# A change to a kernel

A Trainium2 kernel in Tile. Each change is traced through the code before it is run; then its result is given, and at the end why.

## The inputs

From the reference program:

~~~python
D_MODEL = 1024
BATCH = 1
SEQ = 2048
DEPTH = 1
HEAD_DIM = 64
A_HEADS = D_MODEL // 128
B_HEADS = D_MODEL // 256
C_HEADS = D_MODEL // 256
A_DIM = A_HEADS * HEAD_DIM
B_DIM = B_HEADS * HEAD_DIM
C_DIM = C_HEADS * HEAD_DIM
D_MIX = A_DIM + B_DIM + C_DIM
IN_SPLITS = (A_DIM, A_DIM, A_DIM, A_HEADS, 2 * B_DIM, B_DIM, B_HEADS, B_HEADS, B_DIM, C_DIM, C_DIM, C_DIM, C_DIM)
IN_WIDTH = 3 * A_DIM + A_HEADS + 4 * B_DIM + 2 * B_HEADS + 4 * C_DIM
Q_BLOCK = 128
MLSTM_CHUNK = 64
HGRN_CHUNK = 16
MLSTM_CONV = 4
FFN_CONV = 3
D_FF = ((8 * D_MODEL // 3 + 255) // 256) * 256
EPS = 1e-6
kernel_name = "hymba_fox_mlstm_hgrn2_trunk"
_drawn_inputs = setup_inputs
def setup_inputs(seed: int = 0) -> dict:
    key = jax.random.key(seed)
    ks = jax.random.split(key, 16)
    f32 = jnp.float32
    nrm = lambda k, shape, s: jax.random.normal(k, shape, f32) * s
    gate_offsets = jnp.concatenate([
        jnp.zeros((3 * A_DIM,), f32), jnp.linspace(1.0, 4.0, A_HEADS, dtype=f32),
        jnp.zeros((3 * B_DIM + B_HEADS,), f32), jnp.linspace(3.0, 6.0, B_HEADS, dtype=f32),
        jnp.zeros((B_DIM + 4 * C_DIM,), f32)])
    return {
        "x": nrm(ks[0], (BATCH, SEQ, D_MODEL), 1.0),
        "lb_logits": nrm(ks[1], (DEPTH, C_DIM), 0.5),
        "norm_mix_g": 1.0 + nrm(ks[2], (DEPTH, D_MODEL), 0.02),
        "w_in": nrm(ks[3], (DEPTH, D_MODEL, IN_WIDTH), D_MODEL ** -0.5),
        "b_in": nrm(ks[4], (DEPTH, IN_WIDTH), 0.02) + gate_offsets,
        "a_q_g": 1.0 + nrm(ks[5], (DEPTH, HEAD_DIM), 0.02),
        "a_k_g": 1.0 + nrm(ks[6], (DEPTH, HEAD_DIM), 0.02),
        "b_conv_w": nrm(ks[7], (DEPTH, MLSTM_CONV, 2 * B_DIM), MLSTM_CONV ** -0.5),
        "out_g": 1.0 + nrm(ks[8], (DEPTH, D_MIX), 0.02),
        "w_out": nrm(ks[9], (DEPTH, D_MIX, D_MODEL), D_MIX ** -0.5),
        "norm_ffn_g": 1.0 + nrm(ks[10], (DEPTH, D_MODEL), 0.02),
        "w_up": nrm(ks[11], (DEPTH, D_MODEL, 2 * D_FF), D_MODEL ** -0.5),
        "ffn_conv_w": nrm(ks[12], (DEPTH, FFN_CONV, 2 * D_FF), FFN_CONV ** -0.5),
        "ffn_conv_b": nrm(ks[13], (DEPTH, 2 * D_FF), 0.02),
        "w_down": nrm(ks[14], (DEPTH, D_FF, D_MODEL), D_FF ** -0.5),
    }
def setup_inputs(seed=0):
    import zlib
    import numpy as np
    out = dict(_drawn_inputs(seed))
    spreads = {}
    factors = {'a_q_g': 5.271, 'a_k_g': 5.204, 'out_g': 4.353, 'norm_ffn_g': 4.767, 'ffn_conv_b': 4.729}
    for name, (base, spread) in spreads.items():
        noise = np.random.default_rng([zlib.crc32(name.encode()), seed]).standard_normal(out[name].shape)
        drawn = base * np.exp(spread * noise) if base else spread * noise
        out[name] = __import__('jax').numpy.asarray(drawn.astype(out[name].dtype))
    for name, factor in factors.items():
        out[name] = (out[name] * factor).astype(out[name].dtype)
    return out
~~~

## The kernel

This version passes the check below. Parts that the changes do not touch are left out, as marked.

~~~python
from contextlib import ExitStack
import numpy as np
import concourse.bass as bass
import concourse.tile as tile
from concourse import mybir
from concourse._compat import with_exitstack
F32 = mybir.dt.float32
F32R = mybir.dt.float32r
BF16 = mybir.dt.bfloat16
U8 = mybir.dt.uint8
I32 = mybir.dt.int32
AF = mybir.ActivationFunctionType
ALU = mybir.AluOpType
AX = mybir.AxisListType
PSUM = bass.MemoryType.PSUM
DRAM = bass.MemoryType.DRAM
P = 128
T = 2048
D = 1024
DT = D // P
HD = 64
AH = 8
BH = 4
CH = 4
DFF = 2816
NP = DFF // P
BLK = 512
NBLK = T // BLK
# ... lines 29 to 37 stand in the diff
    "bo ci cg bv b0 b1 c0 c1 k0 k1 q0 q1 v0 v1",
    "bo ci cg bv b0 b1 c0 c1 v1 v0 k0 q0 k1 q1",
)
OFF_AQ, OFF_AK, OFF_AV, OFF_AF = 0, 512, 1024, 1536
OFF_BQK, OFF_BV, OFF_BI, OFF_BF, OFF_BO = 1544, 2056, 2312, 2316, 2320
OFF_CQ, OFF_CF, OFF_CI, OFF_CG = 2576, 2832, 3088, 3344
def shape_consts():
    i = np.arange(P)
    ident = np.eye(P, dtype=np.float32)
    mnat = np.where(i[None, :] > i[:, None], np.float32(NEG), np.float32(0)).astype(np.float32)
    mtr = np.where(i[None, :] < i[:, None], np.float32(NEG), np.float32(0)).astype(np.float32)
# ... lines 49 to 51 left out
    while h < P:
        m = (s // (2 * h) == t // (2 * h)) & ((s // h) % 2 == 0)
        masks.append(m[:, (i // h) % 2 == 1])
# ... lines 55 to 58 left out
    for h in range(BH):
        sel8[h::BH, h] = 1.0
        sel2[h, h // 2, (h % 2) * HD : (h % 2 + 1) * HD] = 1.0
    return {
        "ident": ident,
        "mnat": mnat,
        "mtr": mtr,
# ... lines 66 to 68 left out
    }
class K:
    def __init__(self, ctx, tc, a, out):
        self.ctx, self.tc, self.nc, self.a, self.out = ctx, tc, tc.nc, a, out
        self.n = 0
        self.ready = {}
    def nm(self, s):
        self.n += 1
        return f"{s}_{self.n}"
    def t(self, pool, shape, dt=F32, tag=None, bufs=None):
# ... lines 79 to 84 stand in the diff
    h = k.t(pool, shp, tag=tag + "h")
    u = k.t(pool, shp, tag=tag + "u")
    nc.vector.tensor_scalar(out=ms, in0=ss, scalar1=1.0 / n, scalar2=EPS * epsf, op0=ALU.mult, op1=ALU.add)
    nc.vector.tensor_scalar(out=h, in0=ss, scalar1=-0.5 / n, scalar2=-0.5 * EPS * epsf, op0=ALU.mult, op1=ALU.add)
    nc.vector.tensor_scalar(
# ... lines 90 to 101 stand in the diff
    xn = k.t(pool, [P, D], tag="xn")
    nc.scalar.activation(xn, x, AF.Square, accum_out=ss)
    rstd = k.t(pool, [P, 1], tag="nrs")
    rms_scale(k, pool, rstd, ss, D, 1.0, "n")
    nc.vector.scalar_tensor_tensor(xn, x, rstd, gb, op0=ALU.mult, op1=ALU.mult)
    to_T(k, psum, ptag, xn, hi, lo, tok)
def norms_to_T(k, pool, psum, ptag, xs, gb, hi, lo, tok):
    nc = k.nc
    n = len(xs)
    ss = k.t(pool, [P, 4], tag="nss")[:, 0:n]
    for i, x in enumerate(xs):
        t = tok + i * P
        nc.scalar.activation(
            lo[:, :, t : t + P], x.rearrange("p (a t) -> p a t", t=P), AF.Square, accum_out=ss[:, i : i + 1]
        )
    rstd = k.t(pool, [P, 4], tag="nrs")[:, 0:n]
    rms_scale(k, pool, rstd, ss, D, 1.0, f"n{n}")
    for i, x in enumerate(xs):
        nc.vector.scalar_tensor_tensor(x, x, rstd[:, i : i + 1], gb, op0=ALU.mult, op1=ALU.mult)
        to_T(k, psum, ptag, x, hi, lo, tok + i * P)
def to_T(k, psum, ptag, xn, hi, lo, tok):
    nc = k.nc
    for q in range(2):
        ps = k.t(psum, [P, 4, P], tag=ptag, bufs=2)
        for j in range(4):
            dt = 4 * q + j
            nc.tensor.transpose(ps[:, j, :], xn[:, dt * P : (dt + 1) * P], k.ident)
        h = hi[:, 4 * q : 4 * q + 4, tok : tok + P]
        nc.scalar.activation(h, ps, AF.Copy)
        nc.vector.tensor_tensor(lo[:, 4 * q : 4 * q + 4, tok : tok + P], ps, h.bitcast(F32), op=ALU.subtract)
def load_split(k, wp, src, tag="w", n=2):
    nc = k.nc
    width = src.shape[1]
    hi = k.t(wp, [P, DT, width], F32R, tag=tag + "hi")
    lo = k.t(wp, [P, DT, width], F32R, tag=tag + "lo")
    for q in range(0, DT, n):
        raw = k.t(wp, [P, n, width], tag=tag + "raw")
        nc.sync.dma_start(raw, src[q * P : (q + n) * P, :].rearrange("(dt p) c -> p dt c", p=P))
        h = hi[:, q : q + n, :]
        nc.scalar.activation(h, raw, AF.Copy)
        nc.gpsimd.tensor_tensor(lo[:, q : q + n, :], raw, h.bitcast(F32), op=ALU.subtract)
    return hi, lo
def mm3(nc, out, lhs, rhs, n, lsl, rsl):
    for i in range(n):
        for j, (a, b) in enumerate(((0, 0), (0, 1), (1, 0))):
            nc.tensor.matmul(out, lsl(lhs[a], i), rsl(rhs[b], i), start=(i == 0 and j == 0), stop=(i == n - 1 and j == 2))
def z_norm(k, hf, b, pz, psum, xbufs):
    hi = k.t(pz, [P, DT, BLK], F32R, tag="hhi")
    lo = k.t(pz, [P, DT, BLK], F32R, tag="hlo")
    n = 1 if hf == b == 0 else sum(bufs for _, _, bufs in xbufs)
    for t in range(0, 4, n):
        xs = []
        for tt in range(t, t + n):
            t0 = hf * HALF + b * BLK + tt * P
            xp, tag, bufs = xbufs[tt % len(xbufs)]
            x = k.t(xp, [P, D], tag=tag, bufs=bufs)
            k.nc.sync.dma_start(x, k.a["x"][0, t0 : t0 + P, :])
            if t0 == 0:
                k.nc.sync.dma_start(k.gmix, k.a["norm_mix_g"][0:1, :].broadcast_to([P, D]))
            xs.append(x)
        norms_to_T(k, pz, psum, "t", xs, k.gmix, hi, lo, t * P)
    return hi, lo
def z_groups(k, hf, pz, wp, psum, xbufs):
    nc = k.nc
    hts = [z_norm(k, hf, 0, pz, psum, xbufs[0])]
    yield
    w_in, b_in = k.a["w_in"][0], k.a["b_in"][0]
    def nat_mm(ps, w, b, tt):
        mm3(nc, ps, hts[b], w, DT, lambda x, i: x[:, i, tt * P : (tt + 1) * P], lambda x, i: x[:, i, :])
    def ct_group(off, dst, r0, c):
        w = load_split(k, wp, w_in[:, off : off + 256], n=4)
        for b in range(2):
            for ct in range(2):
                ps = k.t(psum, [P, BLK], tag="w")
                mm3(nc, ps, w, hts[b], DT, lambda x, i: x[:, i, ct * P : (ct + 1) * P], lambda x, i: x[:, i, :])
                st = k.t(pz, [P, BLK], tag="z", bufs=3)
                nc.scalar.activation(st, ps, AF.Identity, bias=k.col[:, c + ct : c + ct + 1])
                t0 = hf * HALF + b * BLK
                nc.scalar.dma_start(dst[r0 + ct * P : r0 + (ct + 1) * P, t0 : t0 + BLK], st)
                yield ct == 1
    def nat_group(off, kind, g):
# ... lines 183 to 187 left out
        for b in range(2):
# ... lines 189 to 191 left out
            for tp in range(2):
                t0 = hf * HALF + b * BLK + tp * 2 * P
# ... lines 194 to 220 left out
                elif kind[0] == "v":
                    z4 = z.rearrange("p tt (h d) -> p tt h d", d=HD)
                    for tt in range(2):
# ... lines 224 to 226 left out
                        nc.scalar.activation(v[:, :, 0:64], z4[:, tt], AF.Copy)
                        nc.gpsimd.tensor_tensor(
                            v[:, :, 65:129], z4[:, tt], v[:, :, 0:64].bitcast(F32), op=ALU.subtract
                        )
                        nc.sync.dma_start(
                            k.s_v[t0 + tt * P : t0 + (tt + 1) * P, 4 * g : 4 * g + 4, :], v.bitcast(F32)
                        )
                else:
                    if tp == 0:
                        zs, ss = [], k.t(pz, [P, 16], tag="ss")
                    zs.append((z, qk_squares(k, pz, z, ss[:, 8 * tp : 8 * tp + 8]), t0))
                    if tp == 1:
                        qk_norm_T(k, pz, psum, zs, ss, kind, g)
                if gated and tp == 1:
                    pr = k.t(psum, [36, BLK], tag="w")
                    for tt in range(4):
                        nc.tensor.transpose(pr[:, tt * P : (tt + 1) * P], pg[:, tt, :], k.ident)
                    (gates_a if kind == "va" else gates_b)(k, pz, pr, hf * 2 + b)
                yield tp == 1
    groups = {
# ... lines 247 to 252 left out
        "c0": ct_group(OFF_CQ, k.s_c, 0, 4),
# ... lines 254 to 256 left out
        "q0": nat_group(OFF_AQ, "q", 0),
# ... lines 258 to 261 left out
    order = ORDER[hf].split()
    order = order[:2] * 2 + [g for g in order[2:-2] for _ in range(2)] + order[-2:] * 2
    for n, i in enumerate(order):
        if n == 2:
            hts.append(z_norm(k, hf, 1, pz, psum, xbufs[1]))
        for end in groups[i]:
            if end:
                k.ready[i] = k.ready.get(i, 0) + 1
            yield
            if end:
                break
def qk_squares(k, pz, z, ss):
    nc = k.nc
    hi = k.t(pz, [P, 2, 2 * P], F32R, tag="h", bufs=3)
    sq = hi.bitcast(F32).rearrange("p c (a d) -> p (c a) d", d=HD)
    nc.scalar.activation(sq, z.rearrange("p tt (h d) -> p (tt h) d", d=HD), AF.Square)
    nc.vector.tensor_reduce(ss, sq, axis=AX.X, op=ALU.add)
    return hi
def qk_norm_T(k, pz, psum, zs, ss, kind, g):
    nc = k.nc
    rstd = k.t(pz, [P, 16], tag="rstd")
    rms_scale(k, pz, rstd, ss, HD, 1.0, "h")
    gcol = k.gq if kind == "q" else k.gk
    dhi, dlo = (k.s_qh, k.s_ql) if kind == "q" else (k.s_kh, k.s_kl)
    for n, (z, hi, t0) in enumerate(zs):
        z8 = z.rearrange("p tt (h d) -> p (tt h) d", d=HD)
        r8 = rstd[:, 8 * n : 8 * n + 8].unsqueeze(2).broadcast_to([P, 8, HD])
        nc.gpsimd.tensor_tensor(z8, z8, r8, op=ALU.mult)
        ps = k.t(psum, [P, 2, 2 * P], tag="t", bufs=2)
        for c in range(2):
            for tt in range(2):
                nc.tensor.transpose(
                    ps[:, c, tt * P : (tt + 1) * P],
                    z[:, tt, c * P : (c + 1) * P],
                    k.ident,
                )
        lo = k.t(pz, [P, 2, 2 * P], F32R, tag="l", bufs=2)
# ... lines 299 to 305 stand in the diff
    nc = k.nc
    n = z.shape[0]
    nc.vector.scalar_tensor_tensor(lf, z, -1.0, z, op0=ALU.mult, op1=ALU.max)
    nc.scalar.activation(lf, lf, AF.Tanh, scale=0.5)
    nc.scalar.activation(lf, lf, AF.Ln, scale=0.5, bias=k.half[0:n])
    nc.vector.scalar_tensor_tensor(lf, z, 0.0, lf, op0=ALU.min, op1=ALU.add)
def gates_a(k, pz, pr, blk):
    nc = k.nc
    A = slice(0, AH)
# ... lines 315 to 317 left out
    nc.scalar.activation(z[A], pr[A], AF.Copy)
# ... lines 319 to 322 left out
    nc.vector.scalar_tensor_tensor(fl[A], cs[A], -1.0, fc[A].bitcast(F32), op0=ALU.mult, op1=ALU.subtract)
    bs = slice(blk * BLK, (blk + 1) * BLK)
    nc.sync.dma_start(k.s_fc[:, 0, bs], fc[A].bitcast(F32))
    nc.sync.dma_start(k.s_fc[:, 1, bs], fl[A].bitcast(F32))
def gates_b(k, pz, pr, blk):
    nc = k.nc
    G, F = slice(0, 4), slice(32, 36)
# ... lines 330 to 334 left out
    nc.scalar.activation(z[0:36], pr[0:36], AF.Copy)
# ... lines 336 to 339 left out
    nc.vector.tensor_tensor(aa[G], z[G], bb[G], op=ALU.subtract)
# ... lines 341 to 353 left out
    rows = g(4)
    ah, al, mh, ml = rows.bitcast(F32R)[G], z.bitcast(F32R)[F], lf.bitcast(F32R)[F], bb.bitcast(F32R)[F]
    nc.vector.tensor_copy(ah, aa[G])
    nc.vector.tensor_tensor(al, aa[G], rows[G], op=ALU.subtract)
    w = lf
    nc.vector.tensor_tensor(ch4(w)[G], mp[G].unsqueeze(2).broadcast_to([4, 4, P]), mm4[G], op=ALU.subtract)
    nc.scalar.activation(rows[32:36], w[G], AF.Exp)
    nc.vector.tensor_tensor(aa4[G], aa4[G], mm4[G, :, P - 1 : P].broadcast_to([4, 4, P]), op=ALU.subtract)
    nc.scalar.activation(rows[64:68], aa[G], AF.Exp)
    nc.vector.tensor_tensor(bb[G], bb[G], mm[G], op=ALU.add)
    nc.scalar.activation(rows[96:100], bb[G], AF.Exp, scale=-1.0)
    nc.vector.tensor_copy(mm[F], mm[G])
    nc.vector.tensor_copy(mh, mm[F])
    nc.vector.tensor_tensor(ml, mm[F], lf[F], op=ALU.subtract)
    for i, x in enumerate((rows[G], z[F], lf[F], bb[F], rows[32:36], rows[64:68], rows[96:100])):
        nc.sync.dma_start(k.s_rows[blk, 4 * i : 4 * i + 4], x)
def phase_b(k, blk, pb, psum):
    nc = k.nc
    t0 = blk * BLK
    qk = k.t(pb, [P, 4, BLK], tag="b_qk")
    for ct in range(4):
# ... lines 375 to 385 left out
        nc.scalar.activation(th, y, AF.Tanh, scale=0.5)
# ... lines 387 to 396 left out
    rows = k.t(pb, [72, BLK], F32R, tag="rows")
# ... lines 398 to 401 left out
    pt = k.t(psum, [P, 4, 12], tag="b")
# ... lines 403 to 433 left out
        nc.tensor.matmul(pe, k.identb, k.mtr.unsqueeze(1).broadcast_to([P, 4, P]), start=False, stop=True)
# ... lines 435 to 439 left out
        ps = [k.t(psum, [P, 2, P], tag="b") for _ in range(2)]
# ... lines 441 to 493 left out
    sq = qk[:, 2:4, :].rearrange("p a (n d) -> p (a n) d", d=HD)
    nc.sync.dma_start(gate, k.s_n[t0 : t0 + BLK, 256:512].rearrange("(tt p) c -> p tt c", p=P))
    nc.scalar.activation(gate, gate, AF.Tanh, scale=0.5)
# ... lines 497 to 499 left out
    num = nd16[:, :, 0:64]
    finish_heads(k, pb, num, r, gate, 1.0, t0, 512, sq, sq)
def finish_heads(k, pb, num, r, gate, epsf, t0, col, sq, out):
    nc = k.nc
    nc.scalar.activation(sq, num, AF.Square)
    ss = k.t(pb, [P, 16], tag="f_ss")
    nc.vector.tensor_reduce(ss, sq, axis=AX.X, op=ALU.add)
    if r is not None:
        nc.vector.tensor_tensor(ss, ss, r, op=ALU.mult)
        nc.vector.tensor_tensor(ss, ss, r, op=ALU.mult)
# ... lines 510 to 513 left out
    nc.vector.tensor_tensor(out, num, s.unsqueeze(2).broadcast_to([P, 16, HD]), op=ALU.mult)
# ... lines 515 to 519 left out
def phase_c(k, blk, pb, psum):
    nc = k.nc
    t0 = blk * BLK
# ... lines 523 to 525 left out
    for j in range(2):
# ... lines 527 to 530 left out
        nc.scalar.activation(th, th, AF.Tanh, scale=0.5)
# ... lines 532 to 540 left out
        nc.scalar.activation(qt, zq, AF.Tanh, scale=0.5)
        q = k.q2
        att = k.t(pb, [P, 4, 2, P], tag="att")
# ... lines 544 to 565 left out
        yield
        for (r, i), eng in zip(heads, engs):
            eng.tensor_tensor(q[r, :, i, :], q[r, :, i, :], chunks(tot[r]), op=ALU.mult)
        h, lv = 1, 0
        while h < P:
# ... lines 571 to 573 left out
            rk = slice(0, P - h if h >= 32 else P)
            ps = k.t(psum, [P, 8, HD], tag="b")
# ... lines 576 to 583 left out
            nc.vector.copy_predicated(
                second(att[rk].rearrange("p c i t -> p (c i) t")),
                k.cmask[rk, lv, :].rearrange("p (n h) -> p n h", h=h).unsqueeze(1).broadcast_to([rk.stop, 8, nb, h]),
                ps[rk].rearrange("p m (n h) -> p m n h", h=h),
            )
            yield
            t4 = tot.rearrange("p (c n two) -> p c n two", c=4, two=2)
            k4 = kk.rearrange("p (c n two h) -> p c n two h", c=4, two=2, h=h)[:, :, :, 0, :]
            for (r, i), eng in zip(heads, engs):
                q4 = second(q[r, :, i, :])
                eng.tensor_tensor(q4, q4, t4[r, :, :, 0:1].broadcast_to([HD, 4, nb, h]), op=ALU.mult)
            engs[2].tensor_tensor(k4, k4, t4[:, :, :, 1:2].broadcast_to([P, 4, nb, h]), op=ALU.mult)
# ... lines 596 to 601 left out
        for c in range(4):
            yield
            cs = slice(c * P, (c + 1) * P)
            po = k.t(psum, [P, 2, HD], tag="b")
            for i in range(2):
                vh = v[:, c, (2 * j + i) * HD : (2 * j + i + 1) * HD]
                nc.tensor.matmul(po[:, i, :], att[:, c, i, :], vh, start=True, stop=False)
                nc.tensor.matmul(po[:, i, :], q[:, c, i, :], k.cstate[:, j, :], start=False, stop=True)
            nc.scalar.activation(oc[:, c, j], po, AF.Copy)
            pk = k.t(psum, [P, P], tag="b")
            nc.tensor.transpose(pk, kk[:, cs], k.ident)
            kn = k.t(pb, [P, P], tag="c_kn")
            nc.scalar.activation(kn, pk, AF.Copy)
            pu = k.t(psum, [P, P], tag="b")
            nc.tensor.matmul(pu, kn, v[:, c, j * P : (j + 1) * P], start=True, stop=True)
            for i in range(2):
                r = slice(i * HD, (i + 1) * HD)
                nc.vector.scalar_tensor_tensor(
# ... lines 620 to 622 left out
                    pu[r, i * HD : (i + 1) * HD],
                    op0=ALU.mult,
                    op1=ALU.add,
                )
    gate = k.t(pb, [P, 4, 256], tag="p4", bufs=2)
    for c in range(0, 4, 2):
        gz = k.t(pb, [P, 2, 256], tag="ld", bufs=2)
        gc = gate[:, c : c + 2, :]
        nc.sync.dma_start(gz, k.s_n[t0 + c * P : t0 + (c + 2) * P, 768:1024].rearrange("(tt p) c -> p tt c", p=P))
        nc.scalar.activation(gc, gz, AF.Tanh, scale=0.5)
        nc.vector.scalar_tensor_tensor(gc, gc, 1.0, gz, op0=ALU.add, op1=ALU.mult)
    nc.gpsimd.tensor_tensor(gate, gate, k.gbc[:, 256:512].unsqueeze(1).broadcast_to([P, 4, 256]), op=ALU.mult)
# ... lines 635 to 648 stand in the diff
    ld(KB[64:68], k.s_one[6:10])
    ld(KB[68:70], k.s_fc[h])
    ld(QA[0:64], k.s_qh[r])
    ld(QA[64:128], k.s_ql[r])
# ... lines 653 to 689 stand in the diff
    d = max(j - 4 * qb, 0)
# ... lines 691 to 787 stand in the diff
    order = [8 * hf + 4 * s + c for hf in range(2) for c in range(4) for s in range(2)]
    x2s = {}
    def load(i):
        y = k.t(py, [P, D], tag="yin", bufs=1)
        nc.sync.dma_start(y, k.s_y[i * P : (i + 1) * P, :])
        yh = k.t(py, [P, DT, P], F32R, tag="yh")
        yl = k.t(py, [P, DT, P], F32R, tag="yl")
        for q in range(2):
            ps = k.t(pst[q], [P, 4, P], tag="ty", bufs=1)
            for j in range(4):
                ct = 4 * q + j
                nc.tensor.transpose(ps[:, j, :], y[:, ct * P : (ct + 1) * P], k.ident)
            qs = slice(4 * q, 4 * q + 4)
            nc.scalar.activation(yh[:, qs, :], ps, AF.Copy)
            nc.vector.tensor_tensor(yl[:, qs, :], ps, yh[:, qs, :].bitcast(F32), op=ALU.subtract)
        return yh, yl
    def norm(i):
        hf, s, c = i // 8, i // 4 % 2, slice(i % 4 * P, (i % 4 + 1) * P)
        x = x2s.pop(i)
        ss = k.t(po, [P, 1], tag="nss")
        xn = k.t(po, [P, D], tag="xn", bufs=1)
        nc.scalar.activation(xn, x, AF.Square, accum_out=ss)
        rstd = k.t(po, [P, 1], tag="nrs")
        rms_scale(k, po, rstd, ss, D, 1.0, "n")
        nc.vector.scalar_tensor_tensor(xn, x, rstd, k.gffn, op0=ALU.mult, op1=ALU.mult)
        for q in range(2):
            ps = k.t(psn, [P, 4, P], tag="tn", bufs=2)
            for j in range(4):
                dt = 4 * q + j
                nc.tensor.transpose(ps[:, j, :], xn[:, dt * P : (dt + 1) * P], k.ident)
            pc = k.t(po, [P, 4, P], tag="pc", bufs=2)
            nc.scalar.activation(pc, ps, AF.Copy)
            nc.sync.dma_start(k.s_h[hf, q, s, :, :, c], pc)
        nc.sync.dma_start(k.s_x2[i * P : (i + 1) * P, :], x)
    y = load(order[0])
    for n, i in enumerate(order):
        x2 = x2s[i] = k.t(po, [P, D], tag="x2", bufs=2)
        nc.sync.dma_start(x2, a["x"][0, i * P : (i + 1) * P, :])
        ynext = load(order[n + 1]) if n + 1 < len(order) else None
        for m in range(2):
            ps = k.t(psw[n % 2], [P, BLK], tag="w", bufs=2)
            ns = slice(m * BLK, (m + 1) * BLK)
# ... lines 830 to 837 left out
def h_tiles(k, fx, names):
    for n in names.split():
        k.hp[n] = tuple(fx.tile([P, 4, BLK], F32R, tag=n + x, name=n + x) for x in "hl")
def h_split(k, n, dt, x, eng):
    h, lo = k.hp[n]
    k.nc.scalar.activation(h[:, dt, :], x, AF.Copy)
    eng.tensor_tensor(lo[:, dt, :], x, h[:, dt, :].bitcast(F32), op=ALU.subtract)
def h_unit(k, hf, part, dt):
# ... lines 846 to 848 left out
    def raw(q, s):
# ... lines 850 to 852 left out
    def sub(x, y):
        t = tmp()
        nc.vector.tensor_tensor(t, x, y, op=ALU.subtract)
        return t
    r12, r22 = raw(0, 1), raw(1, 1)
# ... lines 858 to 875 left out
def up_first(k):
    nc = k.nc
    raws = {}
    for n, q, ct in (("a11", 0, 0), ("a12", 1, 0), ("a22", 1, NP)):
        t = raws[n] = k.t(k.hpool, [P, 4, P], tag="w")
        src = k.a["w_up"][0][q * BLK : (q + 1) * BLK, ct * P : (ct + 1) * P]
# ... lines 882 to 890 left out
def up_blocks(k, fw, p, names):
    nc = k.nc
    def raw(q, ct):
        t = k.t(fw, [P, 4, P], tag="w")
        src = k.a["w_up"][0][q * BLK : (q + 1) * BLK, ct * P : (ct + 1) * P]
# ... lines 896 to 919 left out
    def product(ps, w, n, start=True):
# ... lines 921 to 935 left out
        nc.scalar.activation(u, ps, AF.Identity, scale=cw(2), bias=cw(3))
# ... lines 937 to 945 left out
    held = None
# ... lines 947 to 1012 left out
def ffn_down(k, hf, fw):
    nc = k.nc
    first = {}
# ... lines 1016 to 1019 left out
    def load_g(n, j):
        h, lo = (k.t(fw, [P, BLK], F32R, tag="w") for _ in range(2))
        raw = lo.bitcast(F32)
        nc.sync.dma_start(raw, k.s_g[hf, n, j])
        return raw, h, lo
    def load_w(n, j):
        h, lo = (k.t(fw, [P, BLK], F32R, tag="w") for _ in range(2))
        if n < 4:
            raw = lo.bitcast(F32)
            nc.sync.dma_start(raw, k.s_w[n, j])
        else:
            raw = k.t(fw, [P, BLK], tag="w")
# ... lines 1032 to 1037 left out
    steps = [(n, j) for n in range(7) for j in range(nj)]
    raws, ready = {}, {}
    def loads(i):
        n, j = steps[i]
        raws[i] = load_g(prods[n][0], j), load_w(prods[n][1], j)
# ... lines 1043 to 1068 left out
    def tt(o, x, y, op=ALU.add):
        nc.vector.tensor_tensor(o, x, y, op=op)
    st = {}
# ... lines 1072 to 1088 left out
    def store(n, i):
        if n in where:
            nc.sync.dma_start(quarter(out_at, *where[n])[:, i, :], st["x1" if n == 1 else "x"][i])
    side = {}
# ... lines 1093 to 1095 left out
        side[65] = lambda: up_first(k)
    later = {}
    tail = 3 if hf == 1 else 1
    with k.tc.manual_schedule():
# ... lines 1100 to 1103 left out
        tiles = {}
        for i, (n, j) in enumerate(steps):
# ... lines 1106 to 1115 left out
            if i in later:
                first = later.pop(i)() or first
# ... lines 1118 to 1139 left out
def tile_trunk(tc, a, out):
    with ExitStack() as ctx:
        _trunk(ctx, tc, a, out)
def merge(main, side, rate):
    due = 0.0
    for _ in main:
        due += rate()
        while due >= 1.0:
            due -= 1.0
            if next(side, False) is False:
                due = 0.0
                break
def _trunk(ctx, tc, a, out):
    nc = tc.nc
    k = K(ctx, tc, a, out)
    def pool(stack, name, bufs, **kw):
        if kw.get("space") is not DRAM:
            kw["reuse_waits"] = "tile"
        return stack.enter_context(tc.tile_pool(name=name, bufs=bufs, **kw))
    dp = pool(ctx, "scratch", 1, space=DRAM)
    for name, shape in (
# ... lines 1161 to 1164 left out
        ("s_v", [T, AH, 130]),
        ("s_fc", [AH, 2, T]),
# ... lines 1167 to 1175 left out
        ("s_y", [T, 1024]),
# ... lines 1177 to 1179 left out
    k.ident = cp.tile([P, P], F32, tag="ident", name="ident")
    nc.scalar.dma_start(k.ident, a["ident"])
# ... lines 1182 to 1184 left out
    pool(ctx, "pad", 1, side="right").tile([P, 8], F32, tag="padr", name="padr")
    with ExitStack() as ms:
        cm = pool(ms, "cmix", 1)
        def mconst(name, shape, dt=F32, src=None):
            t = cm.tile(list(shape), dt, tag=name, name=name)
            if src is not None:
                nc.sync.dma_start(t, src)
            return t
        bc = ExitStack()
        pb = pool(bc, "bc", 1, side="right")
        psb = pool(bc, "psb", 3, space=PSUM, side="right")
        k.q2 = pb.tile([P, 4, 2, P], F32, tag="q2", name="q2")
        nc.gpsimd.memset(k.q2, 0.0)
        with ExitStack() as zs:
            pz = pool(zs, "z", 2)
            wp = pool(zs, "w", 2)
            psw = pool(zs, "psw", 3, space=PSUM)
            k.gmix = pz.tile([P, D], F32, tag="gmix", name="gmix", bufs=1)
            xb, xw = ((pb, "v", 2), (pb, "p4", 2)), ((wp, "wraw", 2),)
            z = z_groups(k, 0, pz, wp, psw, (xb, xb))
            next(z)
            pz.tile([P, 24], F32, tag="padz", name="padz", bufs=1)
            state(k, mconst)
            for _ in range(ZC):
                next(z)
            consts(k, a, cp, mconst, pz, psw, cm)
# ... lines 1211 to 1233 stand in the diff
    fx = pool(ctx, "ffnx", 1)
    fx.tile([P, 64], F32, tag="padf", name="padf")
    k.hp = {}
    h_tiles(k, fx, "b11 b21 t1 t2 t4")
    k.hpool = pool(ctx, "hpool", 10)
    with ExitStack() as os_:
        po = pool(os_, "po", 2)
        k.gffn = po.tile([P, D], F32, tag="gffn", name="gffn", bufs=1)
        nc.sync.dma_start(k.gffn, a["norm_ffn_g"][0:1, :].broadcast_to([P, D]))
        pst = pool(os_, "pst", 2, space=PSUM)
        pso = pool(os_, "pso", 2, space=PSUM)
        psz = pool(os_, "psz", 1, space=PSUM)
        phase_out(k, w, py, (psy, psz), po, (psy, pso), pst)
    wo.close()
    fw = pool(ctx, "fw", 23, side="right")
    fx2 = pool(ctx, "ffnx2", 1, side="right")
    h_tiles(k, fx2, "t3 b22")
    psp = [pool(ctx, f"psp{i}", 1, space=PSUM) for i in range(4)]
    k.psp = [psp[i] for i in (2, 3, 1, 0)]
    first = up_first(k)()
    h_parts(k, 0, 1)
    for hf in range(2):
        ffn_up(k, hf, fw, first)
        first = ffn_down(k, hf, fw)
def mixers(k, pb, psum):
    for b in range(NBLK):
        while min(k.ready.get(g, 0) for g in ("bv", "bo", "b0", "b1", "ci", "cg", "c0", "c1")) <= b:
            yield False
        mb, mc = phase_b(k, b, pb, psum), phase_c(k, b, pb, psum)
        for _ in range(6):
            next(mb)
            yield True
        live = [mb, mc]
        while live:
            g = live.pop(0)
            if next(g, g) is not g:
                live.append(g)
            yield True
def state(k, mconst):
# ... lines 1273 to 1279 left out
    k.carry = mconst("carry", [AH, 3])
    nc.vector.memset(k.carry, 0.0)
    nc.vector.memset(k.carry[:, 2:3], NEG)
    k.bstate = mconst("bstate", [P, 2, 2, 65])
    nc.vector.memset(k.bstate, 0.0)
    k.cstate = mconst("cstate", [P, 2, HD])
    nc.vector.memset(k.cstate, 0.0)
def consts(k, a, cp, mconst, pz, psum, cm):
    nc = k.nc
    def cast(dst, src):
        raw = cm.tile([P, P], F32, tag="craw", name=k.nm("craw"))[:, 0 : src.shape[1]]
        nc.sync.dma_start(raw, src)
        nc.vector.tensor_copy(dst, raw)
    k.identb = mconst("identb", [P, P], BF16)
    k.mnat = mconst("mnat", [P, P], BF16)
    k.mtr = mconst("mtr", [P, P], BF16)
    k.allneg = mconst("allneg", [P, P], BF16)
    k.cmask = mconst("cmask", [P, 7, HD], U8)
    nc.vector.tensor_copy(k.identb, k.ident)
    cast(k.mnat, a["mnat"])
    cast(k.mtr, a["mtr"])
    nc.vector.memset(k.allneg, NEG)
    for i in range(7):
        cast(k.cmask[:, i, :], a["cmask"][:, i * HD : (i + 1) * HD])
# ... lines 1304 to 1330 left out
    ps = k.t(psum, [P, 28], tag="t", bufs=2)
# ... lines 1332 to 1336 left out
    for i, src in enumerate((a["ffn_conv_w"][0, 0], a["ffn_conv_w"][0, 1], a["ffn_conv_w"][0, 2], a["ffn_conv_b"][0])):
        fr = k.t(pz, [2 * NP, P], tag="pg")
        nc.sync.dma_start(fr, src.rearrange("(c p) -> c p", p=P))
        ps = k.t(psum, [P, 2 * NP], tag="t", bufs=2)
# ... lines 1341 to 1354 left out
_INS = [
# ... lines 1356 to 1358 left out
def kernel(**inputs):
# ... lines 1360 to 1362 left out
    src = {n: np.ascontiguousarray(inputs[n]) for n in _INS}
# ... lines 1364 to 1373 left out
~~~

## The check

Each version is built for the chip and then run in the instruction-level simulator with its race detector on. The run must end, and the outputs must be finite and agree with the reference within bounds. A version can fail by a data race, a semaphore race, a deadlock, NaN or inf, wrong values, a read of memory that it has not written, or a refusal by the build. The simulator fills memory that was never written with NaN and refuses most reads of bytes that still belong to an earlier tile. Tile gives a tile its slot at its first write; tiles of one tag take their slots in the order in which the code first writes them, while other ready work may be reordered; a deadlock over slots is found when the kernel is built.

## Change 1, to the kernel above

~~~diff
--- before.py
+++ after.py
@@ -29,9 +29,10 @@
 HALF = 1024
 EPS = 1e-6
 NEG = -1e30
-SKEW, LEAD0, LEAD = 2, 8, 22
-PLM = 3
-RZ0, RZ1, RA = 2.2, (2.2, 4.7), 2
+SKEW, LEAD0, LEAD = 3, 8, 22
+PLM = 4
+RZ0, RZ1 = 2.4, (2.4, 7.0)
+WO, WOS = 48, 24
 ZC = 6
 AHEAD = 4
 ORDER = (
@@ -79,6 +80,9 @@
         kw = {} if bufs is None else {"bufs": bufs}
         return pool.tile(list(shape), dt, tag=tag, name=self.nm(tag), **kw)
 def rms_scale(k, pool, out, ss, n, epsf, tag):
+    for _ in rms_steps(k, pool, out, ss, n, epsf, tag):
+        pass
+def rms_steps(k, pool, out, ss, n, epsf, tag):
     nc = k.nc
     shp = list(ss.shape)
     ms = k.t(pool, shp, tag=tag + "m")
@@ -90,12 +94,14 @@
         out=out.bitcast(I32), in0=ms.bitcast(I32), scalar1=-0.5, scalar2=float(0x5F3759DF), op0=ALU.mult, op1=ALU.add
     )
     for _ in range(3):
+        yield
         if shp[1] == 1:
             nc.vector.scalar_tensor_tensor(u, out, h, out, op0=ALU.mult, op1=ALU.mult)
         else:
             nc.vector.tensor_tensor(u, out, out, op=ALU.mult)
             nc.vector.tensor_tensor(u, u, h, op=ALU.mult)
         nc.vector.scalar_tensor_tensor(out, u, 1.5, out, op0=ALU.add, op1=ALU.mult)
+    yield
 def norm_to_T(k, pool, psum, ptag, x, gb, hi, lo, tok):
     nc = k.nc
     ss = k.t(pool, [P, 1], tag="nss")
@@ -299,7 +305,7 @@
         nc.scalar.activation(hi, ps, AF.Copy, scale=gcol)
         nc.vector.scalar_tensor_tensor(lo, ps, gcol, hi.bitcast(F32), op0=ALU.mult, op1=ALU.subtract)
         for dst, src in ((dhi, hi), (dlo, lo)):
-            nc.sync.dma_start(
+            nc.scalar.dma_start(
                 dst[g * 256 : (g + 1) * 256, t0 : t0 + 2 * P].rearrange("(c p) t -> p c t", p=P), src.bitcast(F32)
             )
 def log_sigmoid(k, lf, z):
@@ -635,14 +641,26 @@
     num = oc.rearrange("p c j i d -> p (c j i) d")
     sq = att.rearrange("p c i (n d) -> p (c i n) d", d=HD)
     finish_heads(k, pb, num, None, gate, 4.0, t0, 768, sq, num)
-def att_prep(k, h, pa, psum, st):
-    nc = k.nc
+class Later:
+    def __init__(self):
+        self.t, self.todo = 0, {}
+    def put(self, steps, f):
+        self.todo.setdefault(self.t + steps, []).append(f)
+    def step(self):
+        for f in self.todo.pop(self.t, ()):
+            f()
+        self.t += 1
+    def drain(self):
+        while self.todo:
+            self.step()
+def att_load(k, h, st):
     r = slice(h * HD, (h + 1) * HD)
     QA, KA, QB, KB = (k.t(k.pat[f"{t[1]}{h % 2}"], [P, T], F32R, tag=t) for t in ("QA", "KA", "QB", "KB"))
     V = k.t(k.pat[f"V{h % 2}"], [P, 16, 130], F32R, tag="V")
-    st.update(QA=QA, KA=KA, QB=QB, KB=KB, V=V, h=h, o=None)
+    o = k.t(k.pat[f"o{h % 2}"], [P, 16, 65], tag="ao")
+    st.update(QA=QA, KA=KA, QB=QB, KB=KB, V=V, h=h, o=o)
     def ld(dst, src):
-        nc.sync.dma_start(dst.bitcast(F32), src)
+        k.nc.sync.dma_start(dst.bitcast(F32), src)
     ld(QB[0:64], k.s_qh[r])
     ld(KB[0:64], k.s_kh[r])
     ld(QB[64:70], k.s_one[0:6])
@@ -653,37 +671,45 @@
     ld(KA[0:64], k.s_kl[r])
     ld(KA[64:128], k.s_kh[r])
     ld(V, k.s_v[:, h, :].rearrange("(jt p) c -> p jt c", p=P))
-    for qb in range(4):
-        mx = k.t(pa, [P, 4, 4], tag="mx")
-        if qb < 3:
-            nc.vector.memset(mx, NEG)
-        for i in range(4):
-            q0 = qb * BLK + i * P
-            for kb in range(qb + 1):
-                last = kb == qb
-                n = P * (i + 1) if last else BLK
-                nn = max(n, 256)
-                ps = k.t(psum, [P, BLK], tag="m", bufs=2)
-                nc.tensor.matmul(
-                    ps[:, 0:nn], QB[0:70, q0 : q0 + P], KB[0:70, kb * BLK : kb * BLK + nn], start=True, stop=not last
+def att_maxima(k, sts, pa, ps, later):
+    nc = k.nc
+    for st in sts:
+        for qb in range(4):
+            QB, KB = st["QB"], st["KB"]
+            mx = k.t(pa, [P, 4, 4], tag="mx")
+            if qb < 3:
+                nc.vector.memset(mx, NEG)
+            for i in range(4):
+                q0 = qb * BLK + i * P
+                for kb in range(qb + 1):
+                    last = kb == qb
+                    n = P * (i + 1) if last else BLK
+                    nn = max(n, 256)
+                    m = k.t(ps["m"], [P, BLK], tag="m")
+                    nc.tensor.matmul(
+                        m[:, 0:nn], QB[0:70, q0 : q0 + P], KB[0:70, kb * BLK : kb * BLK + nn], start=True, stop=not last
+                    )
+                    if last:
+                        nc.tensor.matmul(m[:, n - P : n], k.identb, k.mnat, start=False, stop=True)
+                    nc.vector.tensor_reduce(mx[:, i, kb : kb + 1], m[:, 0:n], axis=AX.X, op=ALU.max)
+                    if i < 3 or not last:
+                        yield
+            def rows(mx=mx, QB=QB, qb=qb):
+                m4 = k.t(pa, [P, 4], tag="m4")
+                nc.vector.tensor_reduce(m4, mx, axis=AX.X, op=ALU.max)
+                later.put(1, lambda: put(m4))
+            def put(m4, QB=QB, qb=qb):
+                pm = k.t(ps["x"], [4, P], tag="x")
+                nc.tensor.transpose(pm, m4, k.ident)
+                nc.vector.tensor_tensor(
+                    QB[64:68, qb * BLK : (qb + 1) * BLK].rearrange("p (i q) -> p i q", q=P),
+                    pm.unsqueeze(1).broadcast_to([4, 4, P]),
+                    k.ident[0:4, 0:4].unsqueeze(2).broadcast_to([4, 4, P]),
+                    op=ALU.mult,
                 )
-                if last:
-                    nc.tensor.matmul(ps[:, n - P : n], k.identb, k.mnat, start=False, stop=True)
-                nc.vector.tensor_reduce(mx[:, i, kb : kb + 1], ps[:, 0:n], axis=AX.X, op=ALU.max)
-                if i < 3 or not last:
-                    yield
-        m4 = k.t(pa, [P, 4], tag="m4")
-        nc.vector.tensor_reduce(m4, mx, axis=AX.X, op=ALU.max)
-        pm = k.t(psum, [4, P], tag="m", bufs=2)
-        nc.tensor.transpose(pm, m4, k.ident)
-        nc.vector.tensor_tensor(
-            QB[64:68, qb * BLK : (qb + 1) * BLK].rearrange("p (i q) -> p i q", q=P),
-            pm.unsqueeze(1).broadcast_to([4, 4, P]),
-            k.ident[0:4, 0:4].unsqueeze(2).broadcast_to([4, 4, P]),
-            op=ALU.mult,
-        )
-        yield
-def att_scores(k, st, pa, psum, qb, j):
+            rows()
+            yield
+def att_scores(k, st, pa, ps, qb, j):
     nc = k.nc
     QA, KA, QB, KB = (st[x] for x in ("QA", "KA", "QB", "KB"))
     js = slice(j * P, (j + 1) * P)
@@ -691,97 +717,157 @@
     c0 = min(d * P, 256)
     q0 = d * P
     qs = slice(qb * BLK + c0, (qb + 1) * BLK)
-    ps = k.t(psum, [P, BLK], tag="s", bufs=2)
-    nc.tensor.matmul(ps[:, c0:], KB[0:70, js], QB[0:70, qs], start=True, stop=False)
-    nc.tensor.matmul(ps[:, c0:], KA[:, js], QA[:, qs], start=False, stop=j < 4 * qb)
+    s = k.t(ps["s"], [P, BLK], tag="s")
+    nc.tensor.matmul(s[:, c0:], KB[0:70, js], QB[0:70, qs], start=True, stop=False)
+    nc.tensor.matmul(s[:, c0:], KA[:, js], QA[:, qs], start=False, stop=j < 4 * qb)
     if j >= 4 * qb:
-        nc.tensor.matmul(ps[:, q0 : q0 + P], k.identb, k.mtr, start=False, stop=d < 3)
+        nc.tensor.matmul(s[:, q0 : q0 + P], k.identb, k.mtr, start=False, stop=d < 3)
         if d == 3:
-            nc.tensor.matmul(ps[:, c0:q0], k.identb, k.allneg, start=False, stop=True)
-    pf = k.t(pa, [P, BLK], tag="pf", bufs=3)
-    nc.scalar.activation(pf[:, c0:], ps[:, c0:], AF.Exp)
-    ph = k.t(pa, [P, BLK], F32R, tag="ph", bufs=3)
+            nc.tensor.matmul(s[:, c0:q0], k.identb, k.allneg, start=False, stop=True)
+    pf = k.t(pa, [P, BLK], tag="pf", bufs=4)
+    nc.scalar.activation(pf[:, c0:], s[:, c0:], AF.Exp)
+    ph = k.t(pa, [P, BLK], F32R, tag="ph", bufs=4)
     nc.scalar.activation(ph[:, c0:], pf[:, c0:], AF.Copy)
-    pl = k.t(pa, [P, BLK], F32R, tag="pl", bufs=3)
-    eng = nc.vector if j % PLM == PLM - 1 else nc.gpsimd
-    eng.tensor_tensor(pl[:, c0:], pf[:, c0:], ph[:, c0:].bitcast(F32), op=ALU.subtract)
-    return c0, ph, pl
-def att_values(k, st, pa, psum, qb, j, c0, ph, pl):
-    nc = k.nc
-    V = st["V"]
+    pl = k.t(pa, [P, BLK], F32R, tag="pl", bufs=4)
+    def low(eng):
+        eng.tensor_tensor(pl[:, c0:], pf[:, c0:], ph[:, c0:].bitcast(F32), op=ALU.subtract)
+    return low, (c0, ph, pl)
+def att_values(k, st, pa, ps, later, qb, j, c0, ph, pl):
+    nc = k.nc
+    V, h, o = st["V"], st["h"], st["o"]
     if j == 0:
-        st["po"] = k.t(psum, [65, BLK], tag="pv", bufs=1)
-        if st["o"] is None:
-            st["o"] = k.t(k.pat[f"o{st['h'] % 2}"], [P, 16, 65], tag="ao")
-    po, o = st["po"], st["o"]
+        st["po"] = k.t(ps["pv"], [65, BLK], tag="pv")
+    po = st["po"]
     nj = 4 * qb + 4
     nc.tensor.matmul(po[:, c0:], V[:, j, 0:65], ph[:, c0:], start=j == 0, stop=False)
     nc.tensor.matmul(po[0:64, c0:], V[:, j, 65:129], ph[:, c0:], start=False, stop=False)
     nc.tensor.matmul(po[:, c0:], V[:, j, 0:65], pl[:, c0:], start=False, stop=j == nj - 1)
     if j < nj - 1:
         return
-    oT = k.t(k.pat["oT"], [65, BLK], tag="oT")
-    nc.scalar.activation(oT, po, AF.Copy)
-    pt = k.t(psum, [P, 4, 65], tag="m", bufs=2)
-    for tt in range(4):
-        nc.tensor.transpose(pt[:, tt, :], oT[:, tt * P : (tt + 1) * P], k.ident[0:65, 0:65])
-    nc.vector.tensor_copy(o[:, 4 * qb : 4 * qb + 4, :], pt)
-    if st["h"] == AH - 1:
-        att_finish(k, st["h"], pa, o, 4 * qb, 4)
+    def out():
+        oT = k.t(k.pat["oT"], [65, BLK], tag="oT")
+        nc.scalar.activation(oT, po, AF.Copy)
+        later.put(1, lambda: turn(oT))
+    def turn(oT):
+        pt = k.t(ps["x"], [P, 4, 65], tag="x")
+        for tt in range(4):
+            nc.tensor.transpose(pt[:, tt, :], oT[:, tt * P : (tt + 1) * P], k.ident[0:65, 0:65])
+        later.put(1, lambda: nc.vector.tensor_copy(o[:, 4 * qb : 4 * qb + 4, :], pt))
+    later.put(1, out)
+    if h == AH - 1:
+        att_finish(k, h, pa, o, 4 * qb, 4, later, 4)
     elif qb == 3:
-        att_finish(k, st["h"], pa, o, 0, 16)
-def att_finish(k, h, pa, o, t0, n):
+        att_finish(k, h, pa, o, 0, 16, later, 4)
+def att_finish(k, h, pa, o, t0, n, later, wait):
     nc = k.nc
     o = o[:, t0 : t0 + n, :]
     r = slice(h * HD, (h + 1) * HD)
     num = o[:, :, 0:64]
-    rl = k.t(pa, [P, n], tag="rl")
-    nc.vector.reciprocal(rl, o[:, :, 64])
-    sq = k.t(pa, [P, n, HD], tag="asq", bufs=1)
-    nc.scalar.activation(sq, num, AF.Square)
-    ss = k.t(pa, [P, n], tag="ass")
-    nc.vector.tensor_reduce(ss, sq, axis=AX.X, op=ALU.add)
-    nc.vector.tensor_tensor(ss, ss, rl, op=ALU.mult)
-    nc.vector.tensor_tensor(ss, ss, rl, op=ALU.mult)
-    s = k.t(pa, [P, n], tag="as")
-    rms_scale(k, pa, s, ss, HD, 1.0, "a")
-    nc.vector.tensor_tensor(s, s, rl, op=ALU.mult)
-    nc.vector.tensor_tensor(sq, num, s.unsqueeze(2).broadcast_to([P, n, HD]), op=ALU.mult)
-    nc.gpsimd.tensor_tensor(sq, sq, k.ga[:, r].unsqueeze(1).broadcast_to([P, n, HD]), op=ALU.mult)
-    nc.gpsimd.dma_start(k.s_y[t0 * P : (t0 + n) * P, r].rearrange("(tt p) d -> p tt d", p=P), sq)
-def attention(k, pa, psum):
+    w = {}
+    pieces = [slice(i, i + 4) for i in range(0, n, 4)]
+    def first():
+        w["rl"] = k.t(pa, [P, n], tag="rl")
+        w["sq"] = k.t(pa, [P, n, HD], tag="asq", bufs=1)
+        w["ss"] = k.t(pa, [P, n], tag="ass")
+        nc.vector.reciprocal(w["rl"], o[:, :, 64])
+    def square(c):
+        nc.scalar.activation(w["sq"][:, c], num[:, c], AF.Square)
+    def total(c):
+        nc.vector.tensor_reduce(w["ss"][:, c], w["sq"][:, c], axis=AX.X, op=ALU.add)
+    def scale():
+        nc.vector.tensor_tensor(w["ss"], w["ss"], w["rl"], op=ALU.mult)
+        nc.vector.tensor_tensor(w["ss"], w["ss"], w["rl"], op=ALU.mult)
+        w["s"] = k.t(pa, [P, n], tag="as")
+        w["chain"] = rms_steps(k, pa, w["s"], w["ss"], HD, 1.0, "a")
+    def link():
+        next(w["chain"], None)
+    def times(c):
+        if c.start == 0:
+            nc.vector.tensor_tensor(w["s"], w["s"], w["rl"], op=ALU.mult)
+        nc.vector.tensor_tensor(
+            w["sq"][:, c], num[:, c], w["s"][:, c].unsqueeze(2).broadcast_to([P, 4, HD]), op=ALU.mult
+        )
+    def gain(c):
+        nc.gpsimd.tensor_tensor(
+            w["sq"][:, c], w["sq"][:, c], k.ga[:, r].unsqueeze(1).broadcast_to([P, 4, HD]), op=ALU.mult
+        )
+    def store():
+        nc.sync.dma_start(k.s_y[t0 * P : (t0 + n) * P, r].rearrange("(tt p) d -> p tt d", p=P), w["sq"])
+    i = wait
+    later.put(i, first)
+    for c in pieces:
+        later.put(i, lambda c=c: square(c))
+        later.put(i + 1, lambda c=c: total(c))
+        i += 1
+    i += 1
+    later.put(i, scale)
+    for _ in range(4):
+        later.put(i, link)
+        i += 1
+    for c in pieces:
+        later.put(i, lambda c=c: times(c))
+        later.put(i + 1, lambda c=c: gain(c))
+        i += 1
+    later.put(i + 2, store)
+def attention(k, pa, ps, side):
     sts = [{} for _ in range(AH)]
-    def preps():
-        for h in range(AH):
-            yield from att_prep(k, h, pa, psum, sts[h])
-    prep = preps()
-    for _ in range(LEAD0):
-        next(prep)
-        yield
-    lead, pend = LEAD0, []
-    for h, st in enumerate(sts):
-        for qb in range(4):
-            for j in range(4 * qb + 4):
-                pend.append((st, pa, psum, qb, j, *att_scores(k, st, pa, psum, qb, j)))
-                if len(pend) > SKEW:
-                    att_values(k, *pend.pop(0))
-                for _ in range(2 if lead < LEAD else 1):
-                    next(prep, None)
-                    lead += 1
-                lead -= 1
-                yield
-    for x in pend:
-        att_values(k, *x)
-    yield
-def w_out_load(k, pw, pr):
+    later = Later()
+    with k.tc.manual_schedule():
+        att_load(k, 0, sts[0])
+        att_load(k, 1, sts[1])
+        mx = att_maxima(k, sts, pa, ps, later)
+        for _ in range(LEAD0):
+            next(mx)
+            later.step()
+        lead, pend, low, t = LEAD0, [], None, 0
+        for h, st in enumerate(sts):
+            for qb in range(4):
+                for j in range(4 * qb + 4):
+                    prev, (low, x) = low, att_scores(k, st, pa, ps, qb, j)
+                    pend.append((st, pa, ps, later, qb, j, *x))
+                    for f in side.get(t, ()):
+                        f()
+                    if prev is not None:
+                        prev(k.nc.vector)
+                    if t % PLM < PLM - 1:
+                        low(k.nc.gpsimd)
+                        low = None
+                    for _ in range(2 if lead < LEAD else 1):
+                        next(mx, None)
+                        lead += 1
+                    lead -= 1
+                    if len(pend) > SKEW:
+                        att_values(k, *pend.pop(0))
+                        if h and qb == 0 and j == SKEW - 1 and h + 1 < AH:
+                            att_load(k, h + 1, sts[h + 1])
+                    later.step()
+                    t += 1
+        if low is not None:
+            low(k.nc.vector)
+        for x in pend:
+            att_values(k, *x)
+            later.step()
+        later.drain()
+def w_out_load(k, pw, pr, side, t, every):
     nc = k.nc
     whi = [k.t(pw, [P, D], F32R, tag=f"wohi{ct}") for ct in range(DT)]
     wlo = [k.t(pw, [P, D], F32R, tag=f"wolo{ct}") for ct in range(DT)]
+    raws = {}
+    def load(ct):
+        raws[ct] = k.t(pr, [P, D], tag="woraw")
+        nc.sync.dma_start(raws[ct], k.a["w_out"][0, ct * P : (ct + 1) * P, :])
+    def split(ct, c):
+        nc.scalar.activation(whi[ct][:, c], raws[ct][:, c], AF.Copy)
+    def low(ct, c):
+        nc.gpsimd.tensor_tensor(wlo[ct][:, c], raws[ct][:, c], whi[ct][:, c].bitcast(F32), op=ALU.subtract)
     for ct in range(DT):
-        raw = k.t(pr, [P, D], tag="woraw")
-        nc.sync.dma_start(raw, k.a["w_out"][0, ct * P : (ct + 1) * P, :])
-        nc.scalar.activation(whi[ct], raw, AF.Copy)
-        nc.gpsimd.tensor_tensor(wlo[ct], raw, whi[ct].bitcast(F32), op=ALU.subtract)
+        side.setdefault(t, []).append(lambda ct=ct: load(ct))
+        for i in range(2):
+            c = slice(i * BLK, (i + 1) * BLK)
+            n = t + every // 2 + 4 * i
+            side.setdefault(n, []).append(lambda ct=ct, c=c: split(ct, c))
+            side.setdefault(n + 1, []).append(lambda ct=ct, c=c: low(ct, c))
+        t += every
     return whi, wlo
 def phase_out(k, w, py, pst, po, psw, psn):
     nc, a = k.nc, k.a
@@ -1211,23 +1297,23 @@
             mix = mixers(k, pb, psb)
             merge(z, mix, lambda: RZ0)
             merge(z_groups(k, 1, pz, wp, psw, (xw, xw)), mix, lambda: RZ1[k.ready["c1"] >= 3])
+            for _ in mix:
+                pass
+        bc.close()
+        wo = ExitStack()
+        wor = ExitStack()
         with ExitStack() as at:
             k.pat = {n: pool(at, "at_" + n, 1) for n in ("ga", "oT", "B0", "B1", "A0", "A1", "V1", "o1")}
             pa = pool(at, "att", 2)
             k.pat.update((n, pool(at, "at_" + n, 1)) for n in ("o0", "V0"))
-            psa = pool(at, "psa", 2, space=PSUM)
+            psa = {n: pool(at, "ps" + n, b, space=PSUM) for n, b in (("m", 3), ("s", 2), ("x", 1), ("pv", 2))}
             k.ga = k.pat["ga"].tile([P, 512], F32, tag="ga", name="ga", bufs=1)
             nc.sync.dma_start(k.ga, a["out_g"][0:1, 0:512].broadcast_to([P, 512]))
-            att = attention(k, pa, psa)
-            for _ in mix:
-                for _ in range(RA):
-                    next(att, None)
-            bc.close()
-            wo = ExitStack()
-            wor = ExitStack()
-            w = w_out_load(k, pool(wo, "wo", 1, side="right"), pool(wor, "wor", 1, side="right"))
-            for _ in att:
-                pass
+            side = {}
+            w = w_out_load(
+                k, pool(wo, "wo", 1, side="right"), pool(wor, "wor", 1, side="right"), side, WO, WOS
+            )
+            attention(k, pa, psa, side)
     wor.close()
     py = pool(wo, "y", 2, side="right")
     psy = pool(wo, "psy", 1, space=PSUM, side="right")
~~~

### Trace

1. Hunks in order.
 - Constants: SKEW 3, LEAD0 8, LEAD 22, PLM 4, new rates, WO=48, WOS=24; RA is gone.
 - `rms_scale` now drains a generator, `rms_steps`.
 - The s_qh/s_ql and s_kh/s_kl stores move from the sync queue to the scalar queue.
 - `att_prep` splits into `Later`, `att_load` and `att_maxima`; `ao` is created in `att_load`.
 - `att_scores` returns a deferred `low`; pf/ph/pl go from 3 to 4 bufs.
 - `att_values` and `att_finish` defer their work through `later`, and the s_y store moves from gpsimd to sync.
 - `attention` runs under `manual_schedule()`. `w_out_load` becomes side work.
 - `_trunk` exhausts `mix` and closes `bc` before attention. PSUM pools become m 3, s 2, x 1, pv 2.

2. PSUM: 3+2+1+2 = 8 banks of 2 KiB. Is another PSUM pool still open? psw ends with `zs`, and psb ends at `bc.close()`, which now precedes the new pools. Exactly 8 banks, and it closes.

3. SBUF: pf, ph and pl each gain one 2 KiB buffer, 6 KiB in all. Attention holds about 93 KiB of per-head pools, 28 KiB of `att`, 68 KiB of wo/wor, and small constants: about 197 KiB. The Trainium skill's SBUF page gives about 208 KiB usable. The margin exceeds 5 KiB, although some constants are left out.

4. Does `rms_steps` finish in four links? next 1 runs the prelude to the first yield. nexts 2 and 3 run iterations 0 and 1. next 4 runs iteration 2 and reaches the final yield. `for _ in range(4): later.put(i, link)` is enough.

5. Are QB[64:68] written before the scores read them? A head's maxima take 4, 8, 12 and 16 steps; `rows` runs at steps 4, 12, 24 and 40, and `put` one later-step after. The preamble takes 8 steps, so qb 0 is put in the fifth. Trip t of the early phase runs steps 9+2t and 10+2t: step 12 at t=1 (put at t=2, needed at t=4), step 24 at t=7 (needed at t=12). From t=14 one step per trip runs, step t+23: step 40 at t=17, put at 18, needed at 24. Later heads keep the same lead of 22. The order holds.

6. Loads: `if h and qb == 0 and j == SKEW - 1` fires for head 2 at t=42. That trip has just popped score 39, the last of head 0, so every old V/Q/K read is already written in the program. Maxima of head 2 start at step 81, at t=58. Head 0's `ao` is still used until t=61, but head 2's `ao` is first written after t=80. Closed.

7. Tag `x` has one buffer for `pm` and `pt`. Can `pm` fall between the writes of `pt` and its copy? In steady state puts land at trips 22, 30, 2, 18 mod 40; turn/copy pairs at (8,9), (16,17), (28,29), (4,5). There is no overlap. Early, step 24 gives a put at trip 8, together with head 0's first turn. The put was appended in trip 7's body and the turn in trip 7's `later.step()`, so `pm` is written and read first. Closed.

8. Rings: pl(t) is written with t-1, t-2, t-3 live, four of four; pl(t-4) was read at trip t-1. For t%4==3 the low part runs in the next trip as `prev(k.nc.vector)`, before that trip's own low and three trips ahead of nothing older, so first-write order is kept. At t=319 `low is not None` catches the last one.

9. Side work: loads at t=48, 72, ..., 216; splits at +12 and +16, lows at +13 and +17. The last is 216+17 = 233, below 320. The single `woraw` slot is next written at +24, after its last reader at +17. Closed.

10. `asq` has `bufs=1`. Heads 0 to 6 finish with n=16, once per 40 trips. Offsets from the last value: first and square at 4, squares 4–7, totals 5–8, scale 9, links 9–12, times 13–16, gains 14–17, store 19. One head's finish ends well before the next such one. But head 7 finishes per qb with n=4: does its first finish come after head 6's store?

11. Numbers, relative to head 7's first trip (280). Head 6's last value is popped at trip 2, so its finish has squares 6–9, totals 7–10, scale and first link 11, links 12–14, times 15–18, gains 16–19, store 21. Head 7 qb 0's last value (j=3) is popped at trip 6. Its `first` and `square` come at 10, its `total` at 11. The new `asq` is therefore first written at trip 10, while head 6's `asq` is still to be read by times, gain and store at trips 15 to 21.

12. The slot: `w["sq"] = k.t(pa, [P, n, HD], tag="asq", bufs=1)`, and a tile's release depends on all its accessors. Head 7's square on ScalarE must wait for head 6's store at trip 21. That store needs the gains, which need the `times` on VectorE from trip 15.

13. Can VectorE reach those? At trip 11 the list holds head 6's `scale` and first `link`, then head 7's `total`, a VectorE `tensor_reduce` of the new `asq`. It precedes head 6's links at 12–14 and `times` at 15–18 in the written order. The Trainium skill states that ScalarE and VectorE queues are strict FIFO. So VectorE stops at `total`, `total` waits for `square`, `square` for the slot, the slot for `store`, `store` for `gain`, `gain` for `times`, and `times` stands behind `total`. That is a cycle.

14. Could the scheduler break it by moving `times` ahead? The whole loop is inside `with k.tc.manual_schedule():`, whose name and use point to keeping the written order; its body is not printed. Before the change each finish was emitted whole, so the one-buffer tag had no overlap. ScalarE is also held at `square`, ahead of the Exp of trip 11.

15. Forecast: the only fault met is the one-slot `asq`, overlapped by head 6's long finish and head 7's first short one. It does not depend on timing, provided the written order is kept, and it should be found as a deadlock over slots at the build.

Verdict before the run: it deadlocks (chance of passing: 12 in 100).

### Result

The version deadlocked.

~~~text
DeadlockException: Deadlock detected!
Tile asq_3174_15350 (needed by I-15353, InstActivation from kernel.py::774) is waiting for a slot of tag 'asq' of pool 'att' (bufs=1); all of that tag's slots are held by asq_3148_15265.
Tile s_3194_15408 (needed by I-15409, InstMatmult from kernel.py::721) is waiting for a slot of tag 's' of pool 'pss' (bufs=2); all of that tag's slots are held by s_3176_15354, s_3185_15380.
If the tiles on a line above must be live at the same time, raise bufs= for their tag or give some of them another tag.
  line 1456, in kernel: with tile.TileContext(nc, schedule_with_timeline_sim=True) as tc:
~~~

## Trying a fix

Steps 11 to 13 found it: `asq_3148_15265` is head 6's buffer, `asq_3174_15350` head 7's first; the waiting Exp of `s_3176_15354` keeps `s_3194_15408` out. The two finishes need separate slots; a tag per size costs 2 KiB, against 4 KiB for a second full slot.

~~~diff
--- before.py
+++ after.py
@@ -768,5 +768,5 @@
     def first():
         w["rl"] = k.t(pa, [P, n], tag="rl")
-        w["sq"] = k.t(pa, [P, n, HD], tag="asq", bufs=1)
+        w["sq"] = k.t(pa, [P, n, HD], tag=f"asq{n}", bufs=1 if n == 16 else 2)
         w["ss"] = k.t(pa, [P, n], tag="ass")
         nc.vector.reciprocal(w["rl"], o[:, :, 64])
~~~

Head 7's squares no longer wait for head 6's store at trip 21. Its four finishes begin at trips 10, 18, 30 and 46 and store at 19, 27, 39 and 55, so two slots suffice. The other finish tags keep two slots, never needing three. The new cost is 2 KiB per partition against an estimated margin of about 11 KiB. A fault in left-out lines, or one that the deadlock hid, remains possible. Chance of passing: 86 in 100.

The patched version passed the check.

The pass confirms that separate slots for head 6's and head 7's finishes remove the deadlock, and that the tiles fit. It does not test whether one slot would do for head 7's short finishes. The patch cures the fault for the check: it adds no order, keeps the whole change with its spread finishes, and gives up 2 KiB per partition. The patched version was not run on a chip.

## Why change 1 failed

The deciding rule: instructions that each engine keeps in written order deadlock when a tile waits for a slot and the release of every slot of its tag needs an instruction that stands, in some engine's queue, behind the waiter or behind one that needs the waiter's result. The slot rule is stated with the check; the order is inferred from `manual_schedule()` and the engines' queues. Formerly each call of `att_finish` was emitted whole, so two finishes never interleaved in the one slot.

On a chip. The build stops while the instructions are being ordered, so no program exists and nothing reaches a chip.

The trace in hindsight. The verdict was right, by the right cause, and steps 11 to 13 decided it. Step 10's offsets recount too: with `i += 1` after the pieces, the scale and the first link fall at 4+4+1 = 9, and `i` ends at 17, so the store falls at 19.

Step 6 has one false number: head 0's `ao` is last read by `times`, at t=42+16 = 58; t=61 is the store, which reads `asq`. Its conclusion holds. Step 11 lists `times` among the readers of head 6's `asq`; `times` only writes it, reading `num` and `s`, but that use holds the slot as well. Step 8's "three trips ahead of nothing older" states no checkable fact.

Step 14 rested on `manual_schedule()`, whose body is not printed; the deadlock supports written order. Step 3's total was approximate, but the patched version, with 2 KiB more, still fits.

To carry over. When a helper's instructions are spread over later steps, lay consecutive calls on one timeline, including the last caller with a shorter period, and compare the overlap with the `bufs` of each tag.
